# A transformer block with gated feed-forwards, convolution and attention, with norms

A Trainium2 kernel in Tile, and a series of changes to it. Each change is traced through the code, then its result is given.

The kernel keeps the residual stream in one tile `x_all`, as eight slices `xs[k]` of 128 features by 512 tokens, and runs a gated feed-forward, a convolution and attention mix, a second feed-forward and a final norm. Most of the matrix products with weights use operands split into a rounded `hi` and a remainder `lo`; `split_x` makes `xh[k]` and `xl[k]` from `xs[k]`, and `cast` makes the weight pairs from `raw` tiles loaded on `Q`. Calls are first recorded as `Op` objects, with `before` edges found from overlapping regions of each buffer. `schedule` then simulates the engines and the slots of each tag and returns an order, and `run` emits the real instructions in it. Tile tracks the accesses of those instructions and supplies the semaphores and slot waits.

## The inputs

The reference program's inputs, by name, type and shape:

~~~text
x: float32 [1, 512, 1024]
ffn1_norm: float32 [1, 1024]
ffn1_w13: float32 [1, 1024, 5632]
ffn1_w2: float32 [1, 2816, 1024]
mix_norm: float32 [1, 1024]
w_in: float32 [1, 1024, 2568]
conv_w: float32 [1, 31, 512]
conv_b: float32 [1, 512]
conv_ln_g: float32 [1, 512]
conv_ln_b: float32 [1, 512]
forget_b: float32 [1, 8]
out_norm_conv: float32 [1, 512]
out_norm_attn: float32 [1, 512]
w_out: float32 [1, 1024, 1024]
ffn2_norm: float32 [1, 1024]
ffn2_w13: float32 [1, 1024, 5632]
ffn2_w2: float32 [1, 2816, 1024]
final_norm: float32 [1024]
~~~

## The kernel

This version passes the check below. Parts that the changes do not touch are left out, as marked.

~~~python
from contextlib import ExitStack, contextmanager
import numpy as np
import concourse.bass as bass
import concourse.tile as tile
from concourse import mybir
from concourse._compat import with_exitstack
F32 = mybir.dt.float32
F32R = mybir.dt.float32r
BF16 = mybir.dt.bfloat16
AF = mybir.ActivationFunctionType
ALU = mybir.AluOpType
AX = mybir.AxisListType
P = 128
T = 512
D = 1024
KD = D // P
FF = 2816
NJ = FF // P
HALF = NJ // 2
GROUPS = (tuple(range(8)), tuple(range(11, 19)), (8, 9, 10, 19, 20, 21))
TH = T // 2
DC = 512
NC = DC // P
TAPS = 31
U = 576
H = 8
HD = 64
NT = T // P
VC = 260
EPS = 1e-6
BIG = 1e30
ORDER = "c0 c1 c2 v c3 a0 a1 n a2 a3 w0 w1 w2 w3"
EARLY = 2
PIECE = 2
WARM = 10
DVE_CONV = (1, 3)
STACK = (2, 3)
STORES = ((0, 3), (3, 6), (6, 8))
LAST = ((0, 2), (2, 5), (5, 8))
SPLIT_TILES = 3
LOADS, SPLITS, MISC, PT = 3, 2, 1, 1
BUFS = {"ew": 3, "sm": 4, "sq": 2, "pT": 4}
SEM = {"V": 0.05, "S": 0.05, "G": 0.05, "PE": 0.2, "Q": 2.0}
SAME = {"V": 0.03, "S": 0.02, "G": 0.06, "PE": 0.0, "Q": 0.0}
OVERLAP = {"V": 0.08, "S": 0.1, "G": 0.0, "PE": 0.0, "Q": 0.0}
TILED, UNTILED = 0.1, 0.17
PENALTY = 40.0
URGENT_IN, URGENT_STATS, URGENT_V, URGENT_LF, URGENT_LN, URGENT_END = 20.0, 200.0, 200.0, 200.0, 200.0, 200.0
URGENT_Q, URGENT_OUT, URGENT, URGENT_X = 3.0, 3.0, 80.0, 50.0
G_FFN1, G_MIX, G_FFN2, G_FINAL, G_OC, G_OA, G_LNG, G_LNB, G_CB = 0, 8, 16, 24, 32, 36, 40, 44, 48
G_CW = 52
G_FB = G_CW + NC * TAPS
N_G = G_FB + H
def f32(ap):
    return ap.bitcast(F32)
class View:
    _bytes = np.empty(0, np.uint8)
    def __init__(self, buf, steps, at):
        self.buf, self.steps, self.at = buf, steps, at
    def __getitem__(self, key):
        return View(self.buf, self.steps + [lambda ap: ap[key]], self.at[key])
    def bitcast(self, dt):
        return View(self.buf, self.steps + [lambda ap: ap.bitcast(dt)], self.at)
    def split2(self):
        return View(self.buf, self.steps + [lambda ap: ap.rearrange("p (a b) -> p a b", a=2)],
                    self.at.reshape(self.at.shape[0], 2, -1))
    def over(self, n):
        return View(self.buf, self.steps + [lambda ap: ap.unsqueeze(1).to_broadcast([P, n, ap.shape[-1]])],
                    self.at)
    def columns(self, n):
        return View(self.buf, self.steps + [lambda ap: ap.to_broadcast([P, n])], self.at)
    def spread(self, n):
        return View(self.buf, self.steps + [lambda ap: ap.to_broadcast([n, T])], self.at)
    def ap(self):
        if self.buf.tile is None:
            self.buf.tile = self.buf.make()
        ap = self.buf.tile[:]
        for step in self.steps:
            ap = step(ap)
        return ap
    def region(self):
        row = self.buf.row
        p0, f0 = divmod(self.at.__array_interface__["data"][0] - self.buf.base, row)
        p1, f1 = p0 + self.at.shape[0], f0 + 1
        for n, st in zip(self.at.shape[1:], self.at.strides[1:]):
            f1 += (n - 1) * st
        return p0, p1, f0, f1
    @property
    def n(self):
        return self.at[0].size
class Buf:
    def __init__(self, make, dt, slots):
        self.make, self.dt, self.slots, self.tile = make, dt, slots, None
        self.uses, self.left, self.psum = [], 0, False
class Slots:
    def __init__(self, n):
        self.free, self.queue = [0.0] * n, []
class Op:
    def __init__(self, engine):
        self.engine, self.emits, self.cost, self.table = engine, [], 0.0, None
        self.before, self.after, self.bufs = {}, [], []
        self.rank, self.waits, self.start, self.end, self.follows = 0.0, 0, 0.0, None, None
        self.port, self.tiled, self.late, self.bytes = 0.0, 1.0, 0.0, 0
class Plan:
    SEM, SWITCH = 0.15, 1.3
    def __init__(self, tc):
        self.tc, self.ops, self.tags, self.joined, self.urgency, self.psum = tc, [], {}, None, 0.0, None
    def tile(self, pool, shape, dt, tag, name, bufs=1):
        slots = self.tags.setdefault((id(pool), tag), Slots(bufs))
        buf = Buf(lambda: pool.tile(shape, dt, tag=tag, name=name, bufs=bufs), dt, slots)
        slots.queue.append(buf)
        buf.psum = pool is self.psum
        size = int(np.prod(shape))
        if View._bytes.size < size:
            View._bytes = np.empty(size, np.uint8)
        at = View._bytes[:size].reshape(shape)
        buf.base, buf.row = at.__array_interface__["data"][0], size // shape[0]
        buf.keep = at
        return View(buf, [], at)
    def engine(self, name, target):
        return Engine(self, name, target)
    @contextmanager
    def urgent(self, by):
        before, self.urgency = self.urgency, by if self.urgency == 0.0 else self.urgency
        yield
        self.urgency = before
    def join(self, engine, follows=None):
        self.joined = None
        if engine is not None:
            self.joined = Op(engine)
            self.joined.follows = follows
        return self.joined
    def record(self, engine, target, method, args, kwargs):
# ... lines 134 to 136 left out
        if not op.emits:
            self.ops.append(op)
            op.rank = op.urgent = self.urgency
        out = kwargs.get("out", args[0] if args else None)
        writes = [out, kwargs.get("accum_out")]
        if method == "tensor_tensor_reduce":
            writes.append(args[-1])
        writes = [w for w in writes if isinstance(w, View)]
        reads = [v for v in list(args) + list(kwargs.values())
                 if isinstance(v, View) and not any(v is w for w in writes)]
        for views, is_write in ((reads, False), (writes, True)):
            for v in views:
                p0, p1, f0, f1 = v.region()
                kept = []
                for use in v.buf.uses:
                    o, w, a0, a1, b0, b1, at = use
                    if ((is_write or w) and a0 < p1 and p0 < a1 and b0 < f1 and f0 < b1
                            and np.shares_memory(at, v.at)):
                        if o is not op:
                            op.before[id(o)] = o
                        if is_write and p0 <= a0 and a1 <= p1 and f0 <= b0 and b1 <= f1:
                            continue
                    kept.append(use)
                kept.append((op, is_write, p0, p1, f0, f1, v.at))
                v.buf.uses = kept
                if v.buf not in op.bufs:
                    op.bufs.append(v.buf)
        cost, table = self.price(op, engine, method, args, kwargs, out)
        op.cost += cost
        op.table = table or op.table
        def emit():
            real = [a.ap() if isinstance(a, View) else a for a in args]
            kw = {k: a.ap() if isinstance(a, View) else a for k, a in kwargs.items()}
            ins = getattr(target, method)(*real, **kw)
            self.tc.stamp_issue_order_token(ins.ins, engine)
        op.emits.append(emit)
    def price(self, op, engine, method, args, kwargs, out):
        n = out.n if isinstance(out, View) else 512
        if engine == "PE":
            if method != "matmul":
                return n * 0.00084, None
            part = args[1].at[0].size / P
            if args[1].buf.dt != F32:
                return 0.0133 + n / 2400.0, None
            if part > 0.5:
                return 2 * max(0.02 + n * 0.00069, 0.1), None
            op.tiled = part
            return (0.13 if part > 0.3 else 0.084) * max(n, 64) / P, None
        if method == "dma_start" and engine != "Q":
            return 0.1, None
        psum = any(isinstance(v, View) and v.buf.psum for v in list(args) + list(kwargs.values()))
        if engine == "S":
            cost = (0.143 if psum else 0.2) + n * 0.00083
            if method == "copy":
                return cost, None
            if isinstance(kwargs.get("scale"), View) or isinstance(kwargs.get("bias"), View):
                cost += 0.09
            if "accum_out" in kwargs:
                op.late = 0.1
            return cost, None if args[2] in (AF.Copy, AF.Square, AF.Identity) else args[2]
        if engine == "G":
            op.port = 1.0
            return 0.1 + n * (0.00233 if method.startswith("tensor_") else 0.0008), None
        if engine == "Q":
            op.bytes += n * 4 * P
            return 0.4, None
        if method == "tensor_tensor_scan":
            return 0.06 + n * 0.0022, None
        if method == "reciprocal":
            return 0.15 + n * 0.0062, None
        if method in ("tensor_copy", "tensor_scalar") and not psum:
            return 0.15 + n * 0.0006, None
        if not psum:
            op.port = 1.0
        if method == "scalar_tensor_tensor":
            return 0.15 + n * 0.00118, None
        return 0.15 + n * 0.00105, None
    def schedule(self):
        ops = self.ops
        for i, op in enumerate(ops):
            op.index = i
            for o in op.before.values():
                o.after.append(op)
            op.waits = len(op.before)
            for b in op.bufs:
                b.left += 1
        for op in reversed(ops):
            op.rank += op.cost + max((o.rank - o.urgent + (self.SEM if o.engine != op.engine else 0.0)
                                     for o in op.after), default=0.0)
        for op in ops:
            if op.follows is not None:
                op.rank = op.follows.rank
        engines = sorted({op.engine for op in ops})
        clock = dict.fromkeys(engines, 0.0)
        port = {"V": 0.0, "G": 0.0}
# ... lines 232 to 234 left out
        held = set()
        for op in ops:
            if not op.waits:
                ready[op.engine].append(op)
        order = []
        def earliest(op):
            t = 0.0
            for o in op.before.values():
                t = max(t, o.end + (SAME if o.engine == op.engine else SEM)[o.engine])
            for b in op.bufs:
                if id(b) not in held:
                    if b.slots.queue[0] is not b or not b.slots.free:
                        return None
                    t = max(t, min(b.slots.free))
            return t
        while len(order) < len(ops):
            best = None
            for e in engines:
                pick = None
                for op in ready[e]:
                    t = earliest(op)
                    if t is None:
                        continue
                    t = max(t, clock[e])
                    rank = op.rank
                    if op.table is not None and op.table != table:
                        rank -= PENALTY
                    key = (t, -rank, op.index)
                    if pick is None or key < pick[0]:
                        pick = (key, t, op)
                if pick and (best is None or pick[1] < best[1]):
                    best = pick
            _, t, op = best
            e = op.engine
            ready[e].remove(op)
            cost = op.cost
            if op.table is not None and op.table != table:
                table = op.table
                cost += self.SWITCH
            if e == "PE" and op.tiled != tiled:
                cost += TILED if tiled == 1.0 else UNTILED
                tiled = op.tiled
            if op.port:
                cost += max(0.0, port["G" if e == "V" else "V"] - t)
            op.start, op.end = t, t + cost + op.late
            clock[e] = t + cost - (0.0 if op.late else OVERLAP[e])
            if op.port:
                port[e] = t + cost - (0.1 if e == "G" else 0.0)
            if e == "Q":
                bus = op.end = max(bus, t) + op.bytes / 330e3
            order.append(op)
            for b in op.bufs:
                if id(b) not in held:
                    held.add(id(b))
                    b.slots.queue.pop(0)
                    b.slots.free.remove(min(b.slots.free))
                b.left -= 1
                if b.left == 0:
                    b.slots.free.append(max(u[0].end for u in b.uses if u[0].end is not None) + self.SEM)
            for o in op.after:
                o.waits -= 1
                if o.waits == 0:
                    ready[o.engine].append(o)
        return order
    def run(self):
        order = self.schedule()
        for op in order:
            for emit in op.emits:
                emit()
class Engine:
    def __init__(self, plan, name, target):
        self.plan, self.name, self.target = plan, name, target
    def __getattr__(self, method):
        return lambda *args, **kwargs: self.plan.record(self.name, self.target, method, args, kwargs)
@with_exitstack
def block_kernel(ctx: ExitStack, tc, x_d, w13a, w2a, wag, wvf, wqk, wo, w13b, w2b, par_d, out_d):
    nc = tc.nc
    plan = Plan(tc)
    V, S, PE = plan.engine("V", nc.vector), plan.engine("S", nc.scalar), plan.engine("PE", nc.tensor)
    G, Q = plan.engine("G", nc.gpsimd), plan.engine("Q", nc.sync)
    sb = ctx.enter_context(tc.tile_pool(name="sb", bufs=1))
    pp = ctx.enter_context(tc.tile_pool(name="pp", bufs=1, space=bass.MemoryType.PSUM))
    plan.psum = pp
    dr = ctx.enter_context(tc.tile_pool(name="dr", bufs=1, space=bass.MemoryType.DRAM))
    def tile_(shape, tag, name, bufs=1, dt=F32):
        return plan.tile(sb, shape, dt, tag, name, bufs)
    def bank(tag, name, bufs=1):
        return plan.tile(pp, [P, T], F32, tag, name, bufs)
    def product_bank(name):
        return bank("mm", name, 3)
    def slot(n, name, dt=F32):
        return tile_([P, T], f"r{n}", name, 1, dt)
    par = tile_([P, N_G], "par", "par")
    with plan.urgent(7000.0):
        S.dma_start(out=par[:, :G_MIX], in_=par_d[:, :G_MIX])
    Q.dma_start(out=par[:, G_MIX:], in_=par_d[:, G_MIX:])
    x_all = tile_([P, KD, T], "x", "x")
    xs = [x_all[:, k] for k in range(KD)]
    ones = tile_([P, P], "ones", "ones")
    G.memset(ones, 1.0)
    warm = bank("cv", "warm")
    for i in range(WARM):
        PE.matmul(warm[:, :P], ones, ones, start=True, stop=True)
    mean = tile_([P, 32], "mean", "mean")
    G.memset(mean, 1.0 / DC)
    eps = tile_([P, 1], "eps", "eps")
    G.memset(eps, EPS)
    scrap = tile_([P, 57], "scrap", "scrap")[:, :1]
    with plan.urgent(6000.0):
        S.activation(scrap, eps, AF.Sqrt)
    ident = tile_([P, P], "ident", "ident")
    G.affine_select(out=ident, in_=ones, pattern=[[-1, P]], compare_op=ALU.is_equal, fill=0.0,
                    base=0, channel_multiplier=1)
    ident16 = tile_([P, P], "ident16", "ident16", 1, BF16)
    G.affine_select(out=ident16, in_=ones, pattern=[[-1, P]], compare_op=ALU.is_equal, fill=0.0,
                    base=0, channel_multiplier=1)
    sel = tile_([P, NT, P], "sel", "sel")
    G.memset(sel, 0.0)
    mask16 = tile_([P, P], "mask16", "mask16", 1, BF16)
    G.affine_select(out=mask16, in_=sel[:, 0], pattern=[[-1, P]], compare_op=ALU.is_ge, fill=BIG,
                    base=0, channel_multiplier=1)
    for g in range(NT):
        G.memset(sel[32 * g:32 * g + 1, g], 1.0)
    def down(w2, js, d):
        pieces = []
        for j in js:
            half, k = divmod(j, HALF)
            if pieces and pieces[-1][1] == KD * half + d and pieces[-1][3] == k:
                pieces[-1][3] = k + 1
            else:
                pieces.append([w2, KD * half + d, k, k + 1])
        return pieces
    units = []
    for w13, w2 in ((w13a, w2a), (w13b, w2b)):
# ... lines 369 to 382 left out
    def wide(shape, *args):
        c = shape[2]
        return tile_([P, shape[1], c + -c % 16], *args)[:, :, :c]
    def load(pieces, c, raw, a=0):
        for src, idx, k0, k1 in pieces:
            Q.dma_start(out=raw[:, a:a + k1 - k0, :c],
                        in_=src[idx].rearrange("p (k c) -> p k c", c=c)[:, k0:k1])
            a += k1 - k0
    def raw_unit():
        i = taken[0]
        taken[0] += 1
        pieces, c = units[i]
        raw = wide([P, sum(p[3] - p[2] for p in pieces), c], "raw", f"raw{i}", LOADS)
        load(pieces, c, raw)
        return raw
    def cast(hi, lo, raw):
        S.copy(hi, raw)
        V.tensor_sub(lo, raw, f32(hi))
        return hi, lo
    def unit(raw=None):
        raw = raw or raw_unit()
        shape, n = list(raw.at.shape), taken[0]
        hi = wide(shape, "whi", f"whi{n}", SPLITS, F32R)
        lo = wide(shape, "wlo", f"wlo{n}", SPLITS, F32R)
        return cast(hi, lo, raw)
    def load_and_split(i, raw, hi, lo, a, b):
        (src, idx, _, _), = units[i][0]
        load([(src, idx, a, b)], P, raw, a)
        cast(hi[:, a:b], lo[:, a:b], raw[:, a:b])
    xh = [tile_([P, T], f"xh{k}", f"xh{k}", 1, F32R) for k in range(KD)]
    xl = [tile_([P, T], f"xl{k}", f"xl{k}", 1, F32R) for k in range(KD)]
    def split(hi, lo, src, gain):
        S.activation(hi, src, AF.Copy, scale=gain)
        V.scalar_tensor_tensor(lo, src, gain, f32(hi), ALU.mult, ALU.subtract)
    def split_x(k, g):
        split(xh[k], xl[k], xs[k], par[:, g + k:g + k + 1])
    class Stats:
        def __init__(self, name, n, tag="sq", tokens=T, place=("misc", MISC)):
            self.name, self.n, self.i, self.tag = name, n, 0, tag
            self.acc, self.ps, self.first, self.wait = None, None, True, []
            self.w, self.place = tokens // NT, place
        def square(self, src, engine=S):
            sq = tile_([P, T], self.tag, f"sq_{self.name}{self.i}", BUFS[self.tag])[:, :NT * self.w]
            with plan.urgent(URGENT_STATS):
                if engine is S:
                    S.activation(sq, src, AF.Square)
                else:
                    engine.tensor_tensor(sq, src, src, ALU.mult)
            self.i += 1
            return sq
        def add(self, src, engine=V):
            if self.acc is None:
                self.acc = tile_([P, T], "ssq", f"ssq_{self.name}", 2)
                S.activation(self.acc, src, AF.Square)
            else:
                sq = self.square(src)
                with plan.urgent(URGENT_STATS):
                    engine.tensor_add(self.acc, self.acc, sq)
        def sum(self, pieces, last, weight=None):
            w = self.w
            if self.ps is None:
                self.ps = bank(self.place[0], f"ssq_{self.name}", self.place[1])
            with plan.urgent(URGENT_STATS):
                plan.join("PE")
                for n, piece in enumerate(pieces):
# ... lines 448 to 453 left out
        def pair(self, piece, last, weight=None):
            self.wait.append(piece)
            if len(self.wait) == 2 or last:
                self.sum(self.wait, last, weight)
                self.wait = []
        def spread(self, c):
            w = self.w
            pb = bank(self.place[0], f"rb_{self.name}", self.place[1])[:, :NT * w]
            plan.join("PE")
            for g in range(NT):
                PE.matmul(pb[:, g * w:(g + 1) * w], sel[:, g], c, start=True, stop=True)
            plan.join(None)
            return pb
        def rstd(self, keep=True):
            if self.acc is not None:
                self.sum([self.acc] + self.wait, True)
            w = self.w
            with plan.urgent(URGENT_STATS):
                c = self.compact = tile_([P, P], "rc", f"rc_{self.name}", 2)[:, :w]
                S.activation(c, self.ps[:, :w], AF.Sqrt, bias=eps, scale=1.0 / self.n)
# ... lines 474 to 481 left out
    def in_turn(step):
        for o in stream:
            step.before[id(o)] = o
    def product(ps, w, ah, al):
        hi, lo = w
# ... lines 487 to 516 left out
    def seven(name, d, hidden):
# ... lines 518 to 523 left out
        def form(what, tag, raw):
            t = (tile_([P, 2, n, P], tag, f"{name}{what}{d}", 1, F32R) if what == "A22" else
                 None)
            h, l = (t[:, 0], t[:, 1]) if t is not None else \
                (tile_(shape, tag[m], f"{name}{what}{m}{d}", 1, F32R) for m in range(2))
            w[what] = cast(h, l, raw)
# ... lines 530 to 539 left out
        def seventh(ps, a, b):
            parts = [h[b] for h in hidden]
            product(ps, w[a], [p[0] for p in parts], [p[1] for p in parts])
# ... lines 543 to 547 left out
        seventh(p1, "A11", "B11")
        with plan.urgent(URGENT_X):
            S.copy(sums[:, t1], p1)
        seventh(p24[:, t1], "A12", "B21")
        seventh(p6, "S2", "T2")
        with plan.urgent(URGENT_X):
            V.tensor_add(sums[:, t2], p6, sums[:, t1])
        seventh(p73[:, t1], "S3", "T3")
        seventh(p5[:, t1], "S1", "T1")
        with plan.urgent(URGENT_X):
            V.tensor_add(u3, p5[:, t1], sums[:, t2])
            V.scalar_tensor_tensor(x1, sums.split2(), 0.5, x1, ALU.mult, ALU.add)
            V.scalar_tensor_tensor(x2, u3.over(2), 0.5, x2, ALU.mult, ALU.add)
            V.scalar_tensor_tensor(x1[:, 1], p73[:, t1], 0.5, x1[:, 1], ALU.mult, ALU.add)
        seventh(p24[:, t2], "A22", "T4")
        with plan.urgent(URGENT_X):
            V.scalar_tensor_tensor(x1, p24.split2(), 0.5, x1, ALU.mult, ALU.add)
        seventh(p73[:, t2], "S4", "B22")
        with plan.urgent(URGENT_X):
            V.scalar_tensor_tensor(x2[:, 1], p73[:, t1], 0.5, x2[:, 1], ALU.mult, ALU.add)
            V.scalar_tensor_tensor(x2[:, 0], p73[:, t2], 0.5, x2[:, 0], ALU.mult, ALU.add)
    def ffn(name, stats, g_next):
        state = {"rstd": None}
        def hidden_tile(j, out):
            pg, pu = (bank("s", f"{name}{n}{j}", 2) if name == "f1" and j == 1
                      else product_bank(f"{name}{n}{j}") for n in "gu")
            product(pg, unit(), xh, xl)
            if state["rstd"] is None:
                state["rstd"] = stats.rstd()
            gn, un = (tile_([P, T], "ew", f"{name}{n}{j}", BUFS["ew"]) for n in ("gn", "un"))
            V.tensor_mul(gn, pg, state["rstd"])
            S.activation(gn, gn, AF.Silu)
            product(pu, unit(), xh, xl)
            V.tensor_mul(un, pu, state["rstd"])
            V.tensor_mul(out, un, gn)
        hidden, whole, keep = None, [], None
        for g, js in enumerate(GROUPS):
            last = g == len(GROUPS) - 1
            used = [0]
            def place(what):
                i = used[0]
                used[0] += 1
                if i < 22:
                    return slot(i, f"{name}{g}{what}{i}", F32R)
                return tile_([P, T], ("tap", "k", "ck")[i % 3], f"{name}{g}{what}{i}", 2, F32R)
            before, hidden, held = hidden, [], []
            for i, j in enumerate(js):
                if i % 2 == 0:
                    u = tile_([P, 2, T], "uu", f"{name}u{j}", 2)
                hidden_tile(j, u[:, i % 2])
                if i % 2 or last:
                    held.append((j, u, i % 2))
                if before is not None and i < KD // 2:
                    seven(name, 2 * i, before)
                if before is None or i >= KD // 2 - 1:
                    for j, u, m in held:
                        if last and g_next is None:
                            if keep is None:
                                keep = slot(12, "keep").split2()
                            if j in js[:2]:
                                S.copy(keep[:, m], u[:, m, t2])
                            whole.append((keep if j in js[:2] else u[:, :, t2], m))
                        hidden.append(cast(place("ah"), place("al"), u[:, m]) if last else
                                      blocks(f"{name}{j}", u, place))
                    held = []
# ... lines 613 to 615 left out
        for d in range(first):
# ... lines 617 to 621 left out
            if d < KD - 1:
                nstats.add(xs[d])
                if g_next is None:
                    S.activation(xs[d], xs[d], AF.Copy, scale=par[:, G_FINAL + d:G_FINAL + d + 1])
            else:
                nstats.wait = [nstats.square(xs[d])]
# ... lines 628 to 635 left out
        def update(d, ts, po):
            with plan.urgent(URGENT_END):
                V.scalar_tensor_tensor(xs[d][:, ts], po, 0.5, xs[d][:, ts], ALU.mult, ALU.add)
                if behind and ts.stop - ts.start == P:
                    plan.ops[-1].before[id(behind[0])] = behind[0]
                sq = tile_([P, T], "sq", f"sq_out{d}", BUFS["sq"])[:, :ts.stop - ts.start]
                S.activation(sq, xs[d][:, ts], AF.Square)
            if d < KD - 1:
                with plan.urgent(URGENT_STATS):
                    V.tensor_add(acc[:, ts], acc[:, ts], sq)
                    behind[:] = [plan.ops[-1]]
            with plan.urgent(URGENT_END - 50.0):
                S.activation(xs[d][:, ts], xs[d][:, ts], AF.Copy, scale=par[:, G_FINAL + d:G_FINAL + d + 1])
            return sq
        def scales(name, ts, sq, banks):
            n = (ts.stop - ts.start) // P
            with plan.urgent(URGENT_END):
                ps = bank(*banks[0])
                if n > 1:
                    plan.join("PE")
                for q in range(n):
                    at = slice(ts.start + q * P, ts.start + (q + 1) * P)
                    PE.matmul(ps[:, q:q + 1], acc[:, at], ones[:, :1], start=True, stop=False)
                    if ts.stop == T:
                        in_turn(plan.ops[-1])
                        plan.ops[-1].before[id(summed[0])] = summed[0]
                    PE.matmul(ps[:, q:q + 1], sq[:, q * P:(q + 1) * P], ones[:, :1], start=False, stop=True)
                summed[:] = [plan.ops[-1]]
                plan.join(None)
                c = tile_([P, half // P], "rcol", f"rc_{name}")[:, :n]
                S.activation(c, ps[:, :n], AF.Sqrt, bias=eps, scale=1.0 / D)
                V.reciprocal(c, c)
                if ts.stop == T:
                    waiting[0].before[id(plan.ops[-1])] = plan.ops[-1]
                r = bank(*banks[1])[:, :n * P]
                plan.join("PE")
# ... lines 672 to 675 left out
        def finish(ts, r, by, groups, queues):
            for (a, b), queue in zip(groups, queues):
                xt = x_all[:, a:b, ts]
                with plan.urgent(by - a):
                    V.tensor_mul(xt, xt, r.over(b - a))
                    waiting[:] = [plan.ops[-1]]
                with plan.urgent(2 * URGENT_END - 0.1 * ts.start):
                    queue.dma_start(out=out_d[:, a:b, ts], in_=xt)
        half = T // 2
        behind, summed, waiting = [], [], []
        t3, t4 = slice(half, half + P), slice(half + P, T)
        for d, w in zip(range(first, KD), ws):
            po = product_bank(f"{name}o{d}_0")[:, :half]
            product(po, w, [a[:, t1] for a in ah], [a[:, t1] for a in al])
            sq = update(d, t1, po)
        r = scales("out0", t1, sq, (("cv", "ssq_out0"), ("misc", "rb_out0", MISC)))
        finish(t1, r, URGENT_END - 50.0, STORES, (Q, Q, Q))
        for d, w in zip(range(first, KD - 1), ws):
            po = product_bank(f"{name}o{d}_1")[:, :half]
            product(po, w, [a[:, t2] for a in ah], [a[:, t2] for a in al])
            update(d, t2, po)
        for n, ts in enumerate((t3, t4)):
            po = product_bank(f"{name}o{KD - 1}_{n + 1}")[:, :P]
            head = None
            for k, (u, m) in enumerate(whole):
                step = plan.join("PE", head)
                if head is None:
                    head = step
                    in_turn(step)
                PE.matmul(po, raw[-1][:, k], u[:, m, ts.start - half:ts.stop - half], start=k == 0,
                          stop=k == len(whole) - 1)
                plan.join(None)
                if ts is t4 and k == 4:
                    step.before[id(summed[0])] = summed[0]
            stream[:] = [step]
            sq = update(KD - 1, ts, po)
            r = scales(f"out{n + 1}", ts, sq, ((("s", "ssq_out1", 2), ("pt", "rb_out1", PT)),
                                               (("s", "ssq_out2", 2), ("cv", "rb_out2")))[n])
            finish(ts, r, URGENT_END - 25.0 * (1 - n), (STORES, LAST)[n], ((Q, Q, Q), (Q, S, Q))[n])
    st = Stats("in", D)
    early = []
    for i in range(EARLY):
        early.append([tile_([P, KD, P], "raw", f"raw{i}", LOADS)]
                     + [tile_([P, KD, P], f"w{n}", f"w{n}{i}", SPLITS, F32R) for n in ("hi", "lo")])
    for k in range(KD):
        if k % PIECE == 0:
            for i in range(EARLY):
                with plan.urgent(5000.0 - 100 * k - 10 * i):
                    load_and_split(i, *early[i], k, k + PIECE)
        if k < 0:
            with plan.urgent(7000.0 - 100 * k):
                S.dma_start(out=xs[k], in_=x_d[:, k, :])
        with plan.urgent(4950.0 - 100 * k):
            if k >= 0:
                Q.dma_start(out=xs[k], in_=x_d[:, k, :])
            at_split = len(plan.ops)
            split_x(k, G_FFN1)
    ready = [e[1:] for e in early]
    raw = tile_([P, KD, P], "raw", f"raw{EARLY}", LOADS)
    w = tile_([P, 2, KD, P], "vt", f"w{EARLY}", 1, F32R)
    load_and_split(EARLY, raw, w[:, 0], w[:, 1], 0, KD)
    ready.append([w[:, 0], w[:, 1]])
    taken[0] = EARLY + 1
    last_split = plan.ops[at_split]
    for k in range(KD):
        first = len(plan.ops)
        with plan.urgent(URGENT_IN):
            st.add(xs[k])
        plan.ops[first].before[id(last_split)] = last_split
    later_unit = unit
    def unit(raw=None):
        return ready.pop(0) if ready else later_unit(raw)
    st = ffn("f1", st, G_MIX)
    one = slot(20, "one")
    G.memset(one, 1.0)
    conv = {}
    mix = {}
    def conv_tile(i):
        pg, pa = product_bank(f"pg{i}"), product_bank(f"pa{i}")
        product(pg, unit(), xh, xl)
        if not mix:
            mix["rstd"] = st.rstd()
        rstd = mix["rstd"]
        gn, an = tile_([P, T], "ew", f"gn{i}", BUFS["ew"]), tile_([P, T], "ew", f"an{i}", BUFS["ew"])
        V.tensor_mul(gn, pg, rstd)
        S.activation(gn, gn, AF.Sigmoid)
        product(pa, unit(), xh, xl)
        V.tensor_mul(an, pa, rstd)
        u = tile_([P, U], f"u{i}", f"u{i}")[:, :TAPS - 1 + T]
        G.memset(u[:, :TAPS - 1], 0.0)
        V.tensor_mul(u[:, TAPS - 1:], an, gn)
        acc = slot(16 + i, f"acc{i}")
        a = bank("cv", f"conv{i}") if i in DVE_CONV else acc
        for j in range(TAPS):
            w = par[:, G_CW + i * TAPS + j:G_CW + i * TAPS + j + 1]
            bias = par[:, G_CB + i:G_CB + i + 1]
            if i in DVE_CONV and j == 0:
                V.tensor_scalar(a, u[:, 0:T], w, bias, ALU.mult, ALU.add)
# ... lines 774 to 788 left out
    def values():
        plan.urgency = URGENT_V
        pr = bank("misc", "pr", MISC)
        PE.transpose(pr[:, :P], st.compact, ident)
        rcol = tile_([P, NT], "rcol", "rcol")
        V.tensor_copy(rcol, pr[:, 0:P:32])
        plan.urgency = 0.0
        for c in range(2):
            pv = [product_bank(f"pv{c}_{t}") if t < 2 else bank("s", f"pv{c}_{t}", 2) for t in range(NT)]
            for kh in range(2):
                hi, lo = unit()
                for t in range(NT):
                    ts_ = slice(t * P, (t + 1) * P)
                    o = pv[t][:, :VC]
                    head = None
                    for k in range(KD // 2):
                        kk = kh * (KD // 2) + k
                        step = plan.join("PE", head)
                        if head is None:
                            head = step
                            in_turn(step)
                        PE.matmul(o, xh[kk][:, ts_], hi[:, k], start=kk == 0, stop=False)
                        PE.matmul(o, xh[kk][:, ts_], lo[:, k], start=False, stop=False)
                        PE.matmul(o, xl[kk][:, ts_], hi[:, k], start=False, stop=kk == KD - 1)
                        plan.join(None)
                    stream[:] = [step]
            plan.urgency = URGENT_V
            for t in range(NT):
                rc = rcol[:, t:t + 1]
                S.activation(vt[:, t, 4 * HD * c:4 * HD * (c + 1)], pv[t][:, :4 * HD], AF.Copy, scale=rc)
                V.scalar_tensor_tensor(zf[:, t, 4 * c:4 * c + 4], pv[t][:, 4 * HD:VC], rc,
                                       par[:, G_FB + 4 * c:G_FB + 4 * c + 4], ALU.mult, ALU.add)
            plan.urgency = 0.0
        plan.urgency = URGENT_LF
        lf, e1, e2, e3 = (tile_([P, NT, H], n, n) for n in ("lf", "e1", "e2", "e3"))
        ps = plan.tile(pp, [P, 16, NT, H], F32, "pt", "e", PT)
        p1, p2, p3, p4 = (ps[:, n] for n in range(4))
        V.scalar_tensor_tensor(e1, zf, -1.0, zf, ALU.mult, ALU.min)
        S.activation(p1, e1, AF.Sigmoid)
        chain = plan.join("V")
        chain.cost += 16 * 0.035
        V.tensor_scalar(p2, p1, -1.0, 2.0, ALU.mult, ALU.add)
        V.reciprocal(e2, p2)
        V.tensor_mul(p3, p1, e2)
        V.tensor_mul(e1, p1, e2)
        V.tensor_mul(p4, p3, e1)
        V.tensor_scalar(e3, p4, 1.0 / 17.0, None, ALU.mult)
        for n in (15, 13, 11, 9, 7, 5, 3):
            V.scalar_tensor_tensor(e3, e3, 1.0 / n, p4, ALU.add, ALU.mult)
        V.scalar_tensor_tensor(e3, e3, 1.0, p3, ALU.add, ALU.mult)
        V.tensor_scalar(p2, zf, 0.0, None, ALU.min)
        V.scalar_tensor_tensor(lf, e3, -2.0, p2, ALU.mult, ALU.add)
        plan.join(None)
        plan.urgency = 0.0
        return lf
    def gates(lf):
# ... lines 845 to 847 left out
        for o in stream:
            step.before[id(o)] = o
        for t in range(NT):
            PE.transpose(pc[:H, t * P:(t + 1) * P], lf[:, t], ident)
# ... lines 852 to 854 left out
        rows = plan.tile(dr, [H, T], F32, "cum", "cumd")
        with plan.urgent(500.0):
            Q.dma_start(out=rows, in_=cs[:H])
        cum.append(rows)
        plan.urgency = 0.0
    yh, yl = [None] * 8, [None] * 8
    attn_stats = Stats("attn", DC, "sm")
    def attention(i):
# ... lines 863 to 875 left out
        for b, (own, other) in enumerate(halves):
            w = tile_([P, T], f"q{i % 2}{b}", f"q{i}{b}", 1, F32R if stacked else F32)
            qs.append(w)
            if stacked:
                S.copy(w[own], qn[own])
# ... lines 881 to 888 left out
        for b, (own, other) in enumerate(halves):
            if stacked:
# ... lines 891 to 895 left out
                G.tensor_copy(h[other], h[own])
                ks.append((h, l))
            else:
                ks.append((kn,))
        plan.urgency = URGENT
        ck = []
        for b in range(2):
            h = 2 * i + b
            ck.append(tile_([P, T], "ck", f"ck{h}", 2))
            with plan.urgent(500.0):
                Q.dma_start(out=ck[b], in_=cum[0][h:h + 1, :].spread(P))
        sums = tile_([P, NT, 2], "sums", f"sums{i}", 2)
        po = bank("misc", f"po{i}", MISC) if i == 0 else bank("cv", f"po{i}")
        quarters = []
        for q in range(NT):
            L = (q + 1) * P
            tq = slice(q * P, L)
            pT = []
            for b in range(2):
# ... lines 915 to 930 left out
                plan.join(None)
                pT.append(tile_([P, T], "pT", f"pT{h}_{q}", BUFS["pT"])[:, :L])
                S.copy(pT[b], pt[:, :L])
            quarters.append((q, tq, pT))
            if q == 0:
                continue
# ... lines 937 to 957 left out
        V.tensor_mul(y, po, y)
        split(yh[4 + i], yl[4 + i], y, par[:, G_OA + i:G_OA + i + 1])
        if i < 3:
            attn_stats.add(y)
# ... lines 962 to 964 left out
    def conv_norm():
# ... lines 966 to 977 left out
        for i in range(NC):
            V.tensor_mul(conv[i], conv[i], lr)
            S.activation(conv[i], conv[i], AF.Silu, bias=par[:, G_LNB + i:G_LNB + i + 1],
                         scale=par[:, G_LNG + i:G_LNG + i + 1])
            stats.pair(stats.square(conv[i], G), i == NC - 1)
            yh[i], yl[i] = slot(2 * i, f"yh{i}", F32R), slot(2 * i + 1, f"yl{i}", F32R)
            split(yh[i], yl[i], conv[i], par[:, G_OC + i:G_OC + i + 1])
        return stats.rstd()
    def w_out(part, d, w, r):
        ps = product_bank(f"wo{part}{d}")
        product(ps, [o[:, 4 * (d % 2):4 * (d % 2) + 4] for o in w], yh[4 * part:4 * part + 4],
                yl[4 * part:4 * part + 4])
        plan.urgency = URGENT_OUT
        t = tile_([P, T], "ew", f"t{part}{d}", BUFS["ew"])
        V.tensor_mul(t, ps, r)
        V.tensor_add(xs[d], xs[d], t)
        plan.urgency = 0.0
        if part == 1:
            split_x(d, G_FFN2)
            st2.pair(st2.square(xs[d]), d == KD - 1)
# ... lines 998 to 1020 left out
def kernel(x, ffn1_norm, ffn1_w13, ffn1_w2, mix_norm, w_in, conv_w, conv_b, conv_ln_g, conv_ln_b,
# ... lines 1022 to 1026 left out
    def feat(v):
        return np.asarray(v).reshape(-1, P).T
    def columns(w, k=KD):
        return c(w.reshape(k, P, -1, P).transpose(2, 1, 0, 3)).reshape(-1, P, k * P)
    def up(w):
        return columns(np.asarray(w)[0].reshape(D, 2, NJ, P).transpose(0, 2, 1, 3).reshape(D, -1))
    def down(w):
        w = np.asarray(w)[0].reshape(2, HALF * P, D)
        return c(np.concatenate([columns(w[0], HALF), columns(w[1], HALF)], 0))
    wi = np.asarray(w_in)[0]
    def pairs(a, b):
        return columns(np.stack([wi[:, a:a + 512].reshape(D, 4, P), wi[:, b:b + 512].reshape(D, 4, P)],
                                2).reshape(D, -1))
# ... lines 1040 to 1055 left out
    args = [nc.dram_tensor(n, a.shape, mybir.dt.from_np(a.dtype), kind="ExternalInput").ap()
            for n, a in arrays.items()]
    args.append(nc.dram_tensor("out_d", (P, KD, T), F32, kind="ExternalOutput").ap())
# ... lines 1059 to 1064 left out
~~~

## The check

Each version is built for the chip and then run in the instruction-level simulator with its race detector on. The run must end, and the outputs must be finite and agree with the reference within bounds. A version can fail by a data race (a PSUM bank conflict among them), a semaphore race, a deadlock, NaN or inf, wrong values, a read of memory that it has not written, or a refusal by the build. The simulator fills memory that was never written with NaN and refuses most reads of bytes that still belong to an earlier tile. Tile gives a tile its slot at its first write; tiles of one tag take their slots in the order in which the code first writes them, while other ready work may be reordered; a deadlock over slots is found when the kernel is built.

## Change 1, to the kernel above

~~~diff
--- before.py
+++ after.py
@@ -183,6 +183,9 @@
             op.tiled = part
             return (0.13 if part > 0.3 else 0.084) * max(n, 64) / P, None
         if method == "dma_start" and engine != "Q":
+            if isinstance(out, View):
+                op.bytes += n * 4 * P
+                return 0.4, None
             return 0.1, None
         psum = any(isinstance(v, View) and v.buf.psum for v in list(args) + list(kwargs.values()))
         if engine == "S":
@@ -280,8 +283,10 @@
             clock[e] = t + cost - (0.0 if op.late else OVERLAP[e])
             if op.port:
                 port[e] = t + cost - (0.1 if e == "G" else 0.0)
-            if e == "Q":
+            if op.bytes:
                 bus = op.end = max(bus, t) + op.bytes / 330e3
+                if e != "Q":
+                    op.end += SEM["Q"]
             order.append(op)
             for b in op.bufs:
                 if id(b) not in held:
@@ -326,7 +331,7 @@
         return tile_([P, T], f"r{n}", name, 1, dt)
     par = tile_([P, N_G], "par", "par")
     with plan.urgent(7000.0):
-        S.dma_start(out=par[:, :G_MIX], in_=par_d[:, :G_MIX])
+        Q.dma_start(out=par[:, :G_MIX], in_=par_d[:, :G_MIX])
     Q.dma_start(out=par[:, G_MIX:], in_=par_d[:, G_MIX:])
     x_all = tile_([P, KD, T], "x", "x")
     xs = [x_all[:, k] for k in range(KD)]
@@ -722,11 +727,11 @@
             for i in range(EARLY):
                 with plan.urgent(5000.0 - 100 * k - 10 * i):
                     load_and_split(i, *early[i], k, k + PIECE)
-        if k < 0:
-            with plan.urgent(7000.0 - 100 * k):
+        if k < 3:
+            with plan.urgent(6500.0 - 100 * k):
                 S.dma_start(out=xs[k], in_=x_d[:, k, :])
         with plan.urgent(4950.0 - 100 * k):
-            if k >= 0:
+            if k >= 3:
                 Q.dma_start(out=xs[k], in_=x_d[:, k, :])
             at_split = len(plan.ops)
             split_x(k, G_FFN1)
~~~

The change swaps queues at the start, putting the first `par` columns on `Q` and the first three `xs` slices on `S`, and makes the planner charge the `S` loads for bytes on its shared `bus`. Two things are to be checked: whether every reader of `par` and `xs[k]` waits for its load on either queue, and whether the order from `schedule` still lets each `raw` slot be freed before reuse.

`G_MIX` is 8, so the `par` load now on `Q` writes columns 0 to 7, and `split_x(k, G_FFN1)` reads column `k`, one of those eight. The other `par` load writes columns 8 to 183. The tests `k < 3` and `k >= 3` give each `xs[k]` exactly one load, recorded before `split_x`. `record` therefore gives each reader a `before` edge to its load, and Tile makes the emitted reader wait for that DMA's semaphore. The Trainium skill's page "DMA: Bandwidth & Descriptors" states that the full 16 means all data landed, so the wait holds on either queue.

The tag `raw` has `LOADS` = 3 slots, filled by two `early` tiles and the one named with `EARLY`. The fourth tile must be `queue[0]` and find `free` non-empty. An early tile has 12 operations: four pieces of a load, a copy and a subtraction. Its `left` reaches 0 only when all 12 stand in `order`. The new `bus` lines change `op.end`, a time, and never that count, so release precedes reuse.

Verdict: it passes the check.

Result: the version passed the check.

## Change 2, on top of change 1

~~~diff
--- before.py
+++ after.py
@@ -718,7 +718,7 @@
                                                (("s", "ssq_out2", 2), ("cv", "rb_out2")))[n])
             finish(ts, r, URGENT_END - 25.0 * (1 - n), (STORES, LAST)[n], ((Q, Q, Q), (Q, S, Q))[n])
     st = Stats("in", D)
-    early = []
+    early, casts = [], []
     for i in range(EARLY):
         early.append([tile_([P, KD, P], "raw", f"raw{i}", LOADS)]
                      + [tile_([P, KD, P], f"w{n}", f"w{n}{i}", SPLITS, F32R) for n in ("hi", "lo")])
@@ -727,14 +727,21 @@
             for i in range(EARLY):
                 with plan.urgent(5000.0 - 100 * k - 10 * i):
                     load_and_split(i, *early[i], k, k + PIECE)
-        if k < 3:
+                    casts.append(plan.ops[-2])
+                    if k == PIECE:
+                        casts[-1].before[id(second)] = second
+        if k < 2:
             with plan.urgent(6500.0 - 100 * k):
                 S.dma_start(out=xs[k], in_=x_d[:, k, :])
         with plan.urgent(4950.0 - 100 * k):
-            if k >= 3:
+            if k >= 2:
                 Q.dma_start(out=xs[k], in_=x_d[:, k, :])
             at_split = len(plan.ops)
             split_x(k, G_FFN1)
+        if k == 1:
+            second = plan.ops[at_split]
+            for op in casts:
+                second.before[id(op)] = op
     ready = [e[1:] for e in early]
     raw = tile_([P, KD, P], "raw", f"raw{EARLY}", LOADS)
     w = tile_([P, 2, KD, P], "vt", f"w{EARLY}", 1, F32R)
~~~

The change moves `xs[2]` back to `Q` and adds planner edges that place the first operation of `split_x(1, G_FFN1)` between the early weight casts of two pieces. Two things are to be checked: whether `plan.ops[-2]` and `plan.ops[at_split]` name the intended `S` operations, and whether the edges through `casts` and `second` leave the graph in `schedule` without a cycle.

`load_and_split` records three operations for a piece: a `Q` load, then in `cast` an `S.copy` and a `V.tensor_sub`. After it, `plan.ops[-1]` is the subtraction and `plan.ops[-2]` the copy on `S`. `at_split` is taken just before `split_x`, whose first call is `S.activation(hi, src, AF.Copy, scale=gain)`, so at `k == 1` `second` is the write of `xh[1]`. Both names hit the intended `S` operations.

With `PIECE` = 2, `casts` holds two copies at `k == 1`, both recorded at `k == 0`; `second` waits for these. At `k == 2` two more copies are recorded, and each gets `second` in its `before`; `second` was bound one trip earlier. Every new edge runs from a lower index in `plan.ops` to a higher one, like the edges of `record`, so no cycle arises.

Slots close no circle either: the two early pairs take 2 of 3 `raw` slots and 2 of 2 of `whi` and `wlo`, and `xh1` has its own tag. The tests `k < 2` and `k >= 2` still load each `xs[k]` once.

Verdict: it passes the check.

Result: the version passed the check.

## Change 3, on top of change 1

~~~diff
--- before.py
+++ after.py
@@ -283,10 +283,8 @@
             clock[e] = t + cost - (0.0 if op.late else OVERLAP[e])
             if op.port:
                 port[e] = t + cost - (0.1 if e == "G" else 0.0)
-            if op.bytes:
+            if e == "Q":
                 bus = op.end = max(bus, t) + op.bytes / 330e3
-                if e != "Q":
-                    op.end += SEM["Q"]
             order.append(op)
             for b in op.bufs:
                 if id(b) not in held:
@@ -331,7 +329,7 @@
         return tile_([P, T], f"r{n}", name, 1, dt)
     par = tile_([P, N_G], "par", "par")
     with plan.urgent(7000.0):
-        Q.dma_start(out=par[:, :G_MIX], in_=par_d[:, :G_MIX])
+        S.dma_start(out=par[:, :G_MIX], in_=par_d[:, :G_MIX])
     Q.dma_start(out=par[:, G_MIX:], in_=par_d[:, G_MIX:])
     x_all = tile_([P, KD, T], "x", "x")
     xs = [x_all[:, k] for k in range(KD)]
~~~

The change returns the first `par` load to `S` and lets only `Q` operations advance `bus`, so that the planner ends an `S` load after its issue cost. Two things are to be checked: whether readers of `xs[0]` to `xs[2]` wait for the data whatever `op.end` says, and whether the order from `schedule` keeps first writes and releases of shared slots free of deadlock.

`S.dma_start(out=xs[k], in_=x_d[:, k, :])` is recorded for `k` 0 to 2 before `split_x(k, G_FFN1)` and before `st.add(xs[k])`. `record` finds the shared 512 columns and puts the load into each reader's `before`, so the reader is emitted later. `op.end` is now the start plus 0.4, but it feeds only times inside the planner. The instruction itself waits on the semaphore that Tile attaches to the DMA; the Trainium skill's page "DMA: Bandwidth & Descriptors" states that the full increment means the data has landed. The same holds for `par` on `S`, whose first load covers columns 0 to 7. The readers wait whatever the planner believes.

`earliest` admits a new buffer only if it is `queue[0]` and `free` is non-empty, and `free` grows only when `b.left == 0`, after every operation on the old tile is in `order`. A shorter `op.end` alters the times compared, not these tests. `par` and `x` are single tiles with their own tags, so the moved loads contend for no slot. Every release still stands before the first write that needs it.

Verdict: it passes the check.

Result: the version passed the check.

## Change 4, on top of change 1

~~~diff
--- before.py
+++ after.py
@@ -730,8 +730,8 @@
         if k < 3:
             with plan.urgent(6500.0 - 100 * k):
                 S.dma_start(out=xs[k], in_=x_d[:, k, :])
-        with plan.urgent(4950.0 - 100 * k):
-            if k >= 3:
+        else:
+            with plan.urgent(4950.0 - 100 * k):
                 Q.dma_start(out=xs[k], in_=x_d[:, k, :])
             at_split = len(plan.ops)
             split_x(k, G_FFN1)
~~~

The change joins the two tests on `k` into one `if`/`else`, with the `Q` load, `at_split` and `split_x(k, G_FFN1)` in the `else` branch and the last two outside `plan.urgent`. Two things are to be checked: whether `last_split` still names an operation recorded before the `st.add` calls that depend on it, and whether every `xh[k]` and `xl[k]` is written before `product` reads it.

At `k` = 7 the `else` branch sets `at_split` and then records `split_x(7, G_FFN1)`, so `plan.ops[at_split]` is the activation that writes `xh[7]`. The `st.add` loop comes afterwards and adds edges back to that earlier operation. `last_split` is sound.

For `k` = 0, 1 and 2 the `if` branch records only `S.dma_start(out=xs[k], in_=x_d[:, k, :])`. `split_x` now stands in the `else`, so it runs for `k` 3 to 7 alone: five of eight pairs are written, and `xh[0]` to `xh[2]` and `xl[0]` to `xl[2]` have no writer here. The other printed call of `split_x`, in `w_out`, serves `G_FFN2`, long after the first feed-forward.

The first `hidden_tile` calls `product(pg, unit(), xh, xl)` with all eight pairs. No earlier use of `xh[0]` exists, so `record` can give that read no edge to a write, and nothing has filled the tile, which has its own tag `xh0`. The matmul reads `xh[0]` from memory never written; on a chip the product would also be wrong.

Verdict: it reads memory that it has not written, or goes out of bounds.

Result: the version read memory that it had not written, or went out of bounds.

~~~text
RuntimeError: Attempt to read data for sbuf tensor xh0_121 (id: 20) accessed memory that's uninitialized
~~~

## Change 5, on top of change 3

~~~diff
--- before.py
+++ after.py
@@ -728,8 +728,8 @@
         if k < 3:
             with plan.urgent(6500.0 - 100 * k):
                 S.dma_start(out=xs[k], in_=x_d[:, k, :])
-        with plan.urgent(4950.0 - 100 * k):
-            if k >= 3:
+        else:
+            with plan.urgent(4950.0 - 100 * k):
                 Q.dma_start(out=xs[k], in_=x_d[:, k, :])
             at_split = len(plan.ops)
             split_x(k, G_FFN1)
~~~

The change replaces the second test on `k` by an `else`, whose branch holds the `Q` load under `plan.urgent`, followed by `at_split` and `split_x(k, G_FFN1)` outside it. Two things are to be checked: whether all eight pairs of `xh` and `xl` hold split data when the first `hidden_tile` reads them, and whether the order from `schedule` remains free of deadlock with the new ranks of `split_x`.

The loop over `k` is where the input is split before the first feed-forward. With the `else`, the trips `k` = 0, 1 and 2 record, besides the early weight pieces at 0 and 2, one `S.dma_start` each and end; `split_x(k, G_FFN1)` runs for `k` 3 to 7. That makes ten tiles written, `xh[3]` to `xh[7]` and their `xl`, out of sixteen. `xs[0]` to `xs[2]` do arrive, but only `split_x` turns them into `xh` and `xl`. The first `hidden_tile` then issues `product(pg, unit(), xh, xl)` over all eight. `record` finds no earlier use of `xh[0]`, adds no edge to a write, and the matmul is emitted with its operand unfilled. The first place breaks: 384 of the 1024 features hold no split data.

Outside `plan.urgent` the remaining splits start with urgency 0.0, and `rank` enters the choice of the next operation in `schedule` only through `key`, which orders ready operations. The slot tests in `earliest` do not read it, and each `xh{k}` and `xl{k}` tag holds one tile. The lower ranks close no circle over slots, so the kernel is built and its run reads `xh[0]` unwritten.

Verdict: it reads memory that it has not written, or goes out of bounds.

Result: the version read memory that it had not written, or went out of bounds.

~~~text
RuntimeError: Attempt to read data for sbuf tensor xh0_123 (id: 22) accessed memory that's uninitialized
~~~
